# A change to a kernel

A Trainium2 kernel in raw Bass. Each change is traced through the code before it is run; then its result is given, and at the end why.

## The inputs

From the reference program:

~~~python
D_MODEL = 1024
BATCH = 1
SEQ = 512
DEPTH = 2
HEAD_DIM = 64
N_HEADS_A = D_MODEL // HEAD_DIM // 2
N_GROUPS_B = D_MODEL // HEAD_DIM // 2
WIDTH_A = N_HEADS_A * HEAD_DIM
WIDTH_B = N_GROUPS_B * HEAD_DIM
MIX_WIDTH = WIDTH_A + WIDTH_B
MIX_IN_WIDTH = 3 * WIDTH_A + 2 * WIDTH_B
DILATED_PATTERNS = ((128, 1), (512, 4), (2048, 16))
SGU_CHUNK = 128
RWKV_HEADS = D_MODEL // HEAD_DIM
D_DECAY_LORA = 64
D_AAA_LORA = 64
D_MV_LORA = 32
D_GATE_LORA = 160
RWKV_GN_EPS = 64e-5
N_EXPERTS = 16
N_EXPERT_GROUPS = 4
EXPERTS_PER_GROUP = N_EXPERTS // N_EXPERT_GROUPS
TOP_K = 2
D_EXPERT = 256
N_EVEN = (DEPTH + 1) // 2
N_ODD = DEPTH // 2
RMS_EPS = 1e-6
kernel_name = 'hybrid_dilated_sgu_rwkv7_grouped_moe'
~~~

The reference program's inputs, by name, type and shape:

~~~text
x: float32 [1, 512, 1024]
c: float32 [1, 1024]
ada_w: float32 [2, 2, 1024, 3072]
ada_b: float32 [2, 2, 3072]
mix_w_in: float32 [1, 1024, 2560]
mix_w_out: float32 [1, 1024, 1024]
sgu_norm_g: float32 [1, 512]
sgu_w: float32 [1, 8, 128, 128]
sgu_b: float32 [1, 8, 128]
rwkv_mu: float32 [1, 6, 1024]
rwkv_w_rkv: float32 [1, 3, 1024, 1024]
rwkv_w_o: float32 [1, 1024, 1024]
rwkv_w0: float32 [1, 1024]
rwkv_w1: float32 [1, 1024, 64]
rwkv_w2: float32 [1, 64, 1024]
rwkv_a0: float32 [1, 1024]
rwkv_a1: float32 [1, 1024, 64]
rwkv_a2: float32 [1, 64, 1024]
rwkv_v0: float32 [0, 1024]
rwkv_v1: float32 [0, 1024, 32]
rwkv_v2: float32 [0, 32, 1024]
rwkv_g1: float32 [1, 1024, 160]
rwkv_g2: float32 [1, 160, 1024]
rwkv_k_k: float32 [1, 1024]
rwkv_k_a: float32 [1, 1024]
rwkv_r_k: float32 [1, 16, 64]
rwkv_ln_w: float32 [1, 1024]
rwkv_ln_b: float32 [1, 1024]
router_w: float32 [1024, 16]
router_b: float32 [16]
moe_w1: float32 [2, 16, 1024, 256]
moe_w3: float32 [2, 16, 1024, 256]
moe_w2: float32 [2, 16, 256, 1024]
final_norm_g: float32 [1024]
~~~

## The kernel

This version passes the check below. Parts that the changes do not touch are left out, as marked.

~~~python
from contextlib import ExitStack
import concourse.bass as bass
from concourse import mybir
from concourse.alu_op_type import AluOpType as ALU
F32 = mybir.dt.float32
I32 = mybir.dt.int32
ACT = mybir.ActivationFunctionType
AX = mybir.AxisListType.X
P = 128
D = 1024
S = 512
NB = S // P
KC = D // P
HD = 64
NHA = 8
WA = NHA * HD
# ... lines 17 to 22 stand in the diff
NEG = 1e30
MAX_ITEMS = 24
RING = 6
LONG = 2
def bank_plan():
    plan, count = [], {}
    def add(kind, ring="a"):
        plan.append((kind, count.get(kind, 0), ring))
        count[kind] = count.get(kind, 0) + 1
    def norm():
        for c in range(KC):
            add("xTa" if c % 2 else "xTv")
    add("vec")
    add("vec")
    norm()
    add("mod")
# ... lines 39 to 64 stand in the diff
            rwkv_plan(add)
        add("gate")
# ... lines 67 to 76 stand in the diff
        add("gate")
    return plan
# ... lines 79 to 95 left out
        kind = step[0]
# ... lines 97 to 111 left out
        elif kind in ("R", "U", "Y", "dS"):
# ... lines 113 to 119 left out
def scan_steps():
    steps = [("cumulate", 0), ("exponents", 0), ("exponents2", 0), ("scale", 0), ("place", 0)]
    for c in range(KC + 2):
# ... lines 123 to 127 left out
        norm = [(k, c - 2) for k in ("mean", "square", "variance", "rstd", "no step", "output") if c >= 2]
# ... lines 129 to 161 left out
FILLED_TOGETHER = {
    "xT": ("xTa", "xTv"), "mod": ("vec", "mod"), "mixer_in": ("q", "k", "v", "u", "z"),
    "attention": ("score", "pT", "oT"), "gating": ("swT", "mix", "sT"),
    "rwkv_in": ("wl", "al", "gl", "v1", "r1", "k1", "zw", "za", "nrm"),
    "triangles": ("bkT", "bon", "sc", "lo", "X", "Tn", "Tt"), "walk": ("R", "U", "Y", "dS"), "rwkv_out": ("g", "yT"),
# ... lines 167 to 173 stand in the diff
def shared(plan, families, what, sem):
    sems, value = {}, {}
    for family, kinds in families.items():
        count = 0
        for kind, n, _ in plan:
# ... lines 179 to 183 left out
def build(nc, io):
    ctx = ExitStack()
    with ctx:
        def sb(name, shape, dt=F32):
            return ctx.enter_context(nc.sbuf_tensor(name, shape, dt))
        sems = {}
        def sem(name):
            if name not in sems:
                sems[name] = ctx.enter_context(nc.semaphore(name))
            return sems[name]
        arena = sb("arena", [P, 8, 4096])
# ... lines 195 to 198 left out
        HT = area(1, "p (c t) -> p c t", c=KC)
        XN = area(2, "p (b f) -> p b f", b=NB)
        qT = arena[:, 3, 0:2048].rearrange("p (f t) -> p f t", f=4)
        kT = arena[:, 3, 2048:4096].rearrange("p (f t) -> p f t", f=4)
        V0 = arena[:, 4, 0:2048].rearrange("p (b f) -> p b f", b=NB)
        U0 = arena[:, 4, 2048:4096].rearrange("p (b f) -> p b f", b=NB)
# ... lines 205 to 212 stand in the diff
        gz = arena[:, 6:8, :].rearrange("p a n -> p (a n)")[:, 7680:8192]
        WR = sb("WR", [P, 2, KC, 512])
        W2 = sb("W2", [P, 2, 2, D])
# ... lines 216 to 218 left out
        TG = sb("TG", [P, 2, S])
        ident = sb("ident", [P, P])
        ones = sb("ones", [P, P])
        blk = sb("blk", [P, P])
        upper = sb("upper", [P, P])
        w2flat = W2[:, :, :, :].rearrange("p a b c -> p (a b c)")
# ... lines 225 to 230 stand in the diff
        vecB = sb("vecB", [P, 104])
        cact = sb("cact", [P, KC])
        MOD = sb("MOD", [P, NADA, 24])
        GB = sb("GB", [P, D])
        DG = TG[:, :, :].rearrange("p a (b c) -> p (a b) c", c=P)
        ss = sb("ss", [P, NB])
# ... lines 237 to 243 stand in the diff
        RWt = sb("RWt", [P, KC, NEXP])
        rb = sb("rb", [P, NEXP])
# ... lines 246 to 253 left out
        bsT = vecB[:, 96:104]
# ... lines 255 to 272 left out
        def masks(v, link):
            ts, stt = nc.vector.tensor_scalar, nc.vector.scalar_tensor_tensor
            low = tmp[:, 0, :].bitcast(I32)
            v.wait_ge(sem("dist"), 1)
            link(ts(low, DI[:, :], 3, None, ALU.bitwise_and))
            link(ts(MU[:, :], low, 0.0, None, ALU.is_equal))
            link(ts(low, DI[:, :], 15, None, ALU.bitwise_and))
            link(stt(MU[:, :], low, 0.0, MU[:, :], ALU.is_equal, ALU.add))
# ... lines 281 to 287 stand in the diff
            sel = LO[:, 64:128]
            A, B = LO[:, 128:384], LO[:, 384:640]
            rank, m1, m2 = LO[:, 640:704], LO[:, 704:768], LO[:, 768:832]
            at = [1096]
            def small(n):
                at[0] += n
# ... lines 294 to 332 left out
            link(red(s2, b3(B[:, 0:64]), AX, ALU.add))
            link(tt(su, s1, s2, ALU.add))
# ... lines 335 to 340 stand in the diff
            link(ts(nb, tot, 0.0, None, ALU.is_gt))
            for k in range(1, NB):
                link(stt(nb, tot, float(k * P), nb, ALU.is_gt, ALU.add))
# ... lines 344 to 346 left out
            tt(b3(rank), b3(ps[:, 0:64]), base.unsqueeze(1).to_broadcast([P, NB, NEXP]), ALU.add
               ).then_inc(drained["rank"], 1)
# ... lines 349 to 387 left out
        WA2 = w2flat[:, 0:1024]
        BZ = w2flat[:, 1024:2048].rearrange("p (m t) -> p m t", m=2)
# ... lines 390 to 396 stand in the diff
        t1 = arena[:, 1, :].rearrange("p (n j t) -> p n j t", n=8, j=NB)
        Tn = [t1[:, h] for h in range(2)]
# ... lines 399 to 405 left out
        PM = [[wrf[:, (2 * par + h) * 1536:(2 * par + h + 1) * 1536].rearrange("p (j m t) -> p j m t", j=NB, m=3)
# ... lines 407 to 426 left out
        for kind, n, ring in plan:
# ... lines 428 to 431 left out
        filled, full = shared(plan, FILLED_TOGETHER, "filled", sem)
        drained, free = shared(plan, EMPTIED_TOGETHER, "drained", sem)
        def bank(kind, n):
            return PS[:, drained_at[kind, n][0], :]
        def open_bank(pe, kind, n):
            b, before = drained_at[kind, n]
            if before:
                pe.wait_ge(*free(before[0], before[1] + 1))
            return PS[:, b, :]
# ... lines 441 to 443 left out
        for n, kind in ((2, "v1"), (0, "r1"), (1, "k1")):
# ... lines 445 to 455 left out
        def _(sp):
# ... lines 457 to 471 left out
            def ada(L, m):
                n = L * 3 * KC + m
                if n >= 4:
                    sp.wait_ge(sem("ada_step"), n - 3)
                sp.dma_start(aring[:, n % 4, :],
                             io["ada_w"][L // 2, L % 2, (m % KC) * P:(m % KC + 1) * P,
                                         (m // KC) * D:(m // KC + 1) * D]
                             ).then_inc(sem(f"ada_in{n % 4}"), 16)
            def tile(n):
                if n >= 2:
                    k, at = tile_last[n - 2]
# ... lines 483 to 488 left out
            sp.dma_start(X, io["x"][0].rearrange("(b p) f -> p b f", p=P)).then_inc(sem("x_in"), 16)
# ... lines 490 to 493 left out
            for m in range(2 * KC, 3 * KC):
                ada(0, m)
            sp.dma_start(SW, io["sgu_w"][0].rearrange("g i j -> i g j")).then_inc(sem("sw_in"), 16)
            sp.dma_start(gz, io["sgu_norm_g"][0].partition_broadcast(P)).then_inc(sem("gz_in"), 16)
            sp.dma_start(RWt[:, :, :], io["router_w"].rearrange("(c p) e -> p c e", p=P)).then_inc(sem("rw_in"), 16)
            sp.dma_start(rb[:, :], io["router_b"].partition_broadcast(P)).then_inc(sem("rb_in"), 16)
            for m in range(3 * KC):
# ... lines 501 to 511 stand in the diff
                sp.dma_start(xn_dram.rearrange("(b p) f -> p b f", p=P), XN).then_inc(M("rows_out"), 16)
                sp.wait_ge(*full("y", 8 * (layer + 1)))
                sp.wait_ge(M("items"), 1)
                n = sp.value_load(CN[0:1, 0:1], min_val=8, max_val=MAX_ITEMS)
                def load(i, e, slot):
                    w = lambda name: io[name][layer][bass.ds(e, 1)]
# ... lines 518 to 564 left out
            sp.dma_start(WA2[0:HD, :], io["rwkv_w2"][0]).then_inc(sem("wa2_in"), 16)
            sp.dma_start(WA2[HD:P, :], io["rwkv_a2"][0]).then_inc(sem("wa2_in"), 16)
# ... lines 567 to 569 left out
            sp.dma_start(LNW, io["rwkv_ln_w"][0].partition_broadcast(P)).then_inc(sem("ln_in"), 16)
# ... lines 571 to 577 stand in the diff
            moe(1)
            sp.wait_ge(sem("x_done"), 25)
            sp.dma_start(LNW, io["final_norm_g"].partition_broadcast(P)).then_inc(sem("fin_in"), 16)
            for b in range(NB):
                sp.wait_ge(sem("fin"), b + 1)
                sp.dma_start(io["out"][0, b * P:(b + 1) * P, :], XN[:, b, :]).then_inc(sem("out_done"), 16)
            sp.wait_ge(sem("out_done"), 16 * NB)
        @block.gpsimd
        def _(gp):
            done = [0]
            def link(ins):
                done[0] += 1
                ins.then_inc(sem("pool_chain"), 1)
                gp.wait_ge(sem("pool_chain"), done[0])
# ... lines 592 to 618 left out
            def rms(n):
                gp.wait_ge(sem("ms_ready"), n + 1)
                gp.tensor_tensor(rstd[:, :], ms[:, :], mhalf[:, 0:NB], ALU.pow).then_inc(sem("rstd_ready"), 1)
            gp.wait_ge(sem("mhalf_ready"), 1)
            rms(0)
            gp.wait_ge(sem("sw_in"), 16)
# ... lines 625 to 630 stand in the diff
                gp.wait_ge(M("items"), 1)
# ... lines 632 to 673 left out
            gp.wait_ge(sem("blk_ready"), 1)
# ... lines 675 to 680 stand in the diff
            gp.memset(wrf[:, 0:6144], 0.0).then_inc(sem("zeroed"), 1)
# ... lines 682 to 720 left out
        def _(act):
# ... lines 722 to 731 left out
            def hT(n, L):
                for c in range(1, KC, 2):
# ... lines 734 to 737 left out
                    nc.scalar.activation(HT[:, c, :], bank("xTa", k), ACT.Identity, bias=MOD[:, L, c:c + 1],
                                         scale=MOD[:, L, 8 + c:9 + c]).then_inc(drained["xTa"], 1)
            def gate(k):
# ... lines 741 to 754 left out
            for c in range(1, KC, 2):
                nc.scalar.activation(HT[:, c, :], HT[:, c, :], ACT.Identity, bias=MOD[:, 0, c:c + 1],
                                     scale=MOD[:, 0, 8 + c:9 + c]).then_inc(sem("h0_ready"), 1)
            for f in range(4):
                act.wait_ge(*full("k", f + 1))
                nc.scalar.copy(kT[:, f, :], bank("k", f)).then_inc(drained["k"], 1)
            for b in range(NB):
                act.wait_ge(*full("u", b + 1))
                nc.scalar.activation(U0[:, b, :], bank("u", b), ACT.Gelu).then_inc(drained["u"], 1)
            for b in range(NB):
                act.wait_ge(*full("z", b + 1))
                nc.scalar.activation(Z0[:, b, :], bank("z", b), ACT.Gelu).then_inc(drained["z"], 1)
# ... lines 767 to 800 stand in the diff
                L = 2 * layer + 1
                squares(L)
                hT(L, L)
                act.wait_ge(*full("logit", layer + 1))
                nc.scalar.activation(SG[:, :], bank("logit", layer)[:, 0:64], ACT.Sigmoid
                                     ).then_inc(drained["logit"], 1)
# ... lines 807 to 809 left out
                def turned(wait):
                    act.wait_ge(M("tx"), wait)
                    for c in range(4):
                        last = nc.scalar.activation(XgT[:, c, :], PS[:, 0, c * P:(c + 1) * P], ACT.Identity,
                                                    bias=MOD[:, L, c:c + 1], scale=MOD[:, L, 8 + c:9 + c])
# ... lines 815 to 828 left out
            def copy(dst, kind, k, src, func=ACT.Copy):
                act.wait_ge(*full(kind, k + 1))
                nc.scalar.activation(dst, src, func).then_inc(drained[kind], 1)
            def rwkv():
                squares(2)
                hT(2, 2)
                for k in range(8):
                    half, b = k // 4, k % 4
                    copy(V1[:, b, half * 512:half * 512 + 512], "v1", k, bank("v1", k))
                act.wait_ge(*full("wl", 1))
# ... lines 839 to 844 stand in the diff
                def norm(c):
                    act.wait_ge(*free("nrm", c + 1))
                    nc.scalar.activation(RN[c % 2], RN[c % 2], ACT.Sqrt).then_inc(sem("knorm"), 1)
                for c in range(KC):
                    act.wait_ge(*full("zw", c + 1))
                    nc.scalar.activation(SGW[:, c, :], bank("zw", c), ACT.Sigmoid, bias=vecB[:, 48 + c:49 + c]
                                         ).then_inc(drained["zw"], 1)
# ... lines 852 to 854 left out
                    nc.scalar.activation(AR[:, c, :], bank("za", c), ACT.Sigmoid, bias=vecB[:, 56 + c:57 + c]
                                         ).then_inc(drained["za"], 1)
# ... lines 857 to 935 left out
        def _(v):
            done = [0]
            def link(ins):
                done[0] += 1
                ins.then_inc(sem("dve_chain"), 1)
                v.wait_ge(sem("dve_chain"), done[0])
            tt, ts, stt, red = (nc.vector.tensor_tensor, nc.vector.tensor_scalar, nc.vector.scalar_tensor_tensor,
                                nc.vector.tensor_reduce)
            def ada(L, m):
                n = L * 3 * KC + m
                c, third = m % KC, m // KC
                a = acc[:, third * D:(third + 1) * D]
                v.wait_ge(sem(f"ada_in{n % 4}"), 16 * (n // 4 + 1))
                if n == 0:
                    v.wait_ge(sem("c_ready"), 1)
                else:
                    v.wait_ge(sem("ada_step"), n)
                if c == 0:
                    if L:
                        v.wait_ge(*full("mod", L + 1))
                    ts(a, aring[:, n % 4, :], cact[:, 0:1], None, ALU.mult).then_inc(sem("ada_step"), 1)
                else:
                    stt(a, aring[:, n % 4, :], cact[:, c:c + 1], a, ALU.mult, ALU.add).then_inc(sem("ada_step"), 1)
            def mod(k):
                L, cols = (0, (slice(0, 16), slice(16, 24))[k]) if k < 2 else (k - 1, slice(0, 24))
                v.wait_ge(*full("mod", k + 1))
                tt(MOD[:, L, cols], bank("mod", k)[:, cols], vecA[:, 24 * L + cols.start:24 * L + cols.stop], ALU.add
                   ).then_inc(drained["mod"], 1)
                v.wait_ge(*free("mod", k + 1))
                if k != 1:
                    ts(MOD[:, L, 8:16], MOD[:, L, 8:16], 1.0, None, ALU.add).then_inc(sem("mod_ready"), 1)
                else:
                    nc.vector.engine_nop().then_inc(sem("mod_ready"), 1)
# ... lines 969 to 972 left out
            def normed(n):
                for b in range(NB):
                    ts(XN[:, b, :], X[:, b, :], rstd[:, b:b + 1], None, ALU.mult).then_inc(sem("xn"), 1)
            def hT(n, L):
                for c in range(0, KC, 2):
# ... lines 978 to 981 left out
                    ts(HT[:, c, :], bank("xTv", k), MOD[:, L, 8 + c:9 + c], MOD[:, L, c:c + 1], ALU.mult, ALU.add
                       ).then_inc(drained["xTv"], 1)
            def diag(k, L):
                if k:
                    v.wait_ge(*full("gate", 2 * k))
# ... lines 987 to 993 stand in the diff
                    k = 8 * layer + n
                    v.wait_ge(*full("y", k + 1))
                    cols = slice(half * 512, half * 512 + 512)
# ... lines 997 to 1002 stand in the diff
                nc.vector.tensor_copy(dst[:, :], bank("vec", k)[:, 0:104]).then_inc(drained["vec"], 1)
            for m in range(13):
                ada(0, m)
            rms(0, sem("ss_ready"), 4, D)
# ... lines 1007 to 1009 left out
            for c in range(0, KC, 2):
                v.wait_ge(*full("xTv", c // 2 + 1))
                nc.vector.tensor_copy(HT[:, c, :], bank("xTv", c // 2)).then_inc(drained["xTv"], 1)
# ... lines 1013 to 1020 left out
            todo = [(0, m) for m in range(2 * KC, 3 * KC)] + [(L, m) for L in (1, 2, 3) for m in range(3 * KC)]
            def some_ada(n):
                for _ in range(n):
                    ada(*todo.pop(0))
            for f in range(4):
                v.wait_ge(*full("q", f + 1))
                ts(qT[:, f, :], bank("q", f), -(HD ** -0.5), None, ALU.mult).then_inc(drained["q"], 1)
# ... lines 1028 to 1067 stand in the diff
                    if i >= 2:
                        v.wait_ge(*full("oT", i - 1))
                    tt(OB[:, i % 2, :].rearrange("p (h d) -> p h d", h=NHA),
# ... lines 1071 to 1095 stand in the diff
                rms(2 + 2 * layer, sem("ss_ready"), 4 * (L + 1), D)
# ... lines 1097 to 1103 stand in the diff
                    for c in range(4, 8):
                        last = ts(XgT[:, c, :], PS[:, 1, (c - 4) * P:(c - 3) * P], MOD[:, L, 8 + c:9 + c],
# ... lines 1106 to 1108 left out
                v.wait_ge(*free("gate", 2 * (L + 1)))
# ... lines 1110 to 1150 left out
            def rwkv():
# ... lines 1152 to 1318 left out
                for k in range(8):
# ... lines 1320 to 1323 left out
                    cols = slice(half * 512, half * 512 + 512)
# ... lines 1325 to 1335 left out
        def _(pe):
            mm = nc.tensor.matmul
# ... lines 1338 to 1347 left out
            def mod(k):
                out = open_bank(pe, "mod", k)
                for j in (range(16), range(16, 24))[k] if k < 2 else range(24):
                    if j % KC == 0:
                        pe.wait_ge(sem("ada_step"), 3 * KC * max(k - 1, 0) + j + KC)
                    last = mm(out[:, j:j + 1], acc[:, j * P:(j + 1) * P], ones[:, 0:1], start=True, stop=True)
                last.then_inc(filled["mod"], 1)
            def gate(k):
                for half in range(2):
                    out = open_bank(pe, "gate", 2 * k + half)
                    pe.wait_ge(sem("diag"), 8 * k + 4 * half + 4)
# ... lines 1359 to 1385 left out
            for k, r in enumerate((VA, VB)):
                out = open_bank(pe, "vec", k)
                nc.tensor.transpose(out[:, 0:104], r[0:104, :], ident[0:104, 0:104]).then_inc(filled["vec"], 1)
# ... lines 1389 to 1392 left out
            for n, kind in enumerate(("q", "k")):
                tile_ready(pe, n)
                for f in range(4):
                    feats(kind, f, f, n, HT)
            mod(1)
            for n, kind in enumerate(("v", "u", "z")):
# ... lines 1399 to 1468 stand in the diff
                norm_T(L)
                hT_ready(L)
                pe.wait_ge(sem("rw_in"), 16)
                out = open_bank(pe, "logit", layer)
                for b in range(NB):
                    for c in range(KC):
# ... lines 1475 to 1480 stand in the diff
                mm(out[:, 0:(NB + 1) * NEXP], upper[:, :], CHX[:, :], start=True, stop=False)
                for k in range(1, NB + 1):
                    last = mm(out[:, k * NEXP:(NB + 1) * NEXP], ones[:, :], CHX[:, 0:(NB + 1 - k) * NEXP],
                              start=False, stop=(k == NB))
                last.then_inc(filled["rank"], 1)
                out = open_bank(pe, "list", layer)
# ... lines 1487 to 1489 left out
                last.then_inc(filled["list"], 1)
                gate(L)
                for kind in ("gate", "list", "rank", "logit", "xTa", "xTv"):
                    pe.wait_ge(*free(kind, {"gate": 2 * (L + 1), "list": layer + 1, "rank": layer + 1,
# ... lines 1494 to 1530 left out
            def rwkv():
# ... lines 1532 to 1575 left out
                for step in scan_steps():
# ... lines 1577 to 1593 left out
                    elif kind == "scores":
                        _, c, j = step
                        at = slice(c * S + j * P, c * S + (j + 1) * P)
                        outs = [open_bank(pe, "sc", nxt("sc")) for h in range(2)]
                        for m in range(2):
                            for h in range(2):
                                lo = slice(h * HD, (h + 1) * HD)
# ... lines 1601 to 1654 left out
                    elif kind in ("R", "U", "Y", "dS"):
# ... lines 1656 to 1658 left out
                        pm = PM[c % 2]
                        at = slice(j * P, (j + 1) * P)
                        out = open_bank(pe, kind, n)
                        cols = [slice(0, HD), slice(HD, P)]
# ... lines 1663 to 1678 left out
                        elif kind == "Y":
# ... lines 1680 to 1686 left out
                            last.then_inc(filled["Y"], 1)
                        else:
# ... lines 1689 to 1693 left out
                            last.then_inc(filled["dS"], 1)
                pe.wait_ge(sem("g2_in"), 32)
                for k in range(8):
                    half, b = k // 4, k % 4
                    out = open_bank(pe, "g", k)
# ... lines 1699 to 1705 stand in the diff
                    for b in range(NB):
                        last = nc.tensor.transpose(out[:, b * P:(b + 1) * P], V1[:, b, c * P:(c + 1) * P], ident[:, :])
                    last.then_inc(filled["yT"], 1)
                gate(2)
# ... lines 1710 to 1718 left out
def kernel(**inputs):
# ... lines 1720 to 1723 left out
    arrays, io = {}, {}
    for name in _INS:
        a = np.ascontiguousarray(inputs[name])
        arrays[f"in_{name}"] = a
        io[name] = nc.dram_tensor(f"in_{name}", a.shape, mybir.dt.from_np(a.dtype), kind="ExternalInput").ap()
    io["out"] = nc.dram_tensor("out", (1, S, D), F32, kind="ExternalOutput").ap()
# ... lines 1730 to 1732 left out
~~~

## The check

Each version is built for the chip and then run in the instruction-level simulator with its race detector on. The run must end, and the outputs must be finite and agree with the reference within bounds. A version can fail by a data race, a semaphore race, a deadlock, NaN or inf, wrong values, a read of memory that it has not written, or a refusal by the build. The simulator fills memory that was never written with NaN and refuses most reads of bytes that still belong to an earlier tile.

## Change 1, to the kernel above

~~~diff
--- before.py
+++ after.py
@@ -17,6 +17,8 @@
 NEXP, NGRP, EPG, DEXP = 16, 4, 4, 256
 NADA = 4
 SPAN = 128
+PPB = NHA // 2
+NPAIR = NB * PPB
 EPS = 1e-6
 GN_EPS = 64e-5
 KAPPA = float(2.718281828459045 ** -0.5)
@@ -39,26 +41,27 @@
     for kind in ("q", "k", "v", "u", "z"):
         for _ in range(4):
             add(kind)
-        if kind == "k":
+        if kind in ("k", "u"):
             add("mod")
-    add("mod")
-    for n in range(NB * NHA + 3):
-        if n < NB * NHA:
-            add("score")
-        if n >= 2 and n - 2 < NB * NHA:
-            add("pT")
-        if n >= 3:
-            if (n - 3) % NHA == 0:
-                add("o", "b")
-        if n >= 3 and (n - 3) % NHA == NHA - 1:
-            add("oT")
     add("swT")
     add("swT")
-    for b in range(NB):
-        add("mix")
-    for b in range(NB):
-        add("sT")
-    add("mod")
+    for n in range(NPAIR + 3):
+        if n < NPAIR:
+            add("score")
+            add("score")
+        if NB <= n < 2 * NB:
+            add("mix")
+        if n >= 2 and n - 2 < NPAIR:
+            add("pT")
+            add("pT")
+        if n >= 3 and (n - 3) % PPB == 0:
+            add("o", "b")
+        if NB + 2 <= n < 2 * NB + 2:
+            add("sT")
+        if n >= 3 and (n - 3) % PPB == PPB - 1:
+            if n == NPAIR + 2:
+                add("mod")
+            add("oT")
     for layer in range(2):
         if layer == 1:
             norm()
@@ -67,10 +70,10 @@
         add("gate")
         for _ in range(2 * NB):
             add("y")
+        norm()
+        add("logit")
         if layer == 0:
             add("mod")
-        norm()
-        add("logit")
         add("rank")
         add("list")
         add("gate")
@@ -167,7 +170,7 @@
     "route": ("logit", "rank", "list"), "y": ("y",), "gate": ("gate",), "o": ("o",)}
 EMPTIED_TOGETHER = {
     "mod_dve": ("vec", "mod"), "xT_act": ("xTa",), "xT_dve": ("xTv",), "mixer_in_act": ("k", "u", "z"),
-    "mixer_in_dve": ("q", "v"), "mixer_act": ("pT", "oT", "swT", "sT"), "mixer_dve": ("score", "mix"), "o_dve": ("o",),
+    "mixer_in_dve": ("q", "v"), "mixer_act": ("pT", "oT", "swT", "sT"), "mixer_dve": ("score",), "mix_dve": ("mix",), "o_dve": ("o",),
     "rwkv_in_act": ("wl", "al", "gl", "v1", "r1", "zw", "za"), "rwkv_in_dve": ("k1", "nrm"),
     "scan_act": ("bkT", "lo", "X", "Tn", "U", "Y"), "scan_dve": ("bon", "sc", "Tt", "R", "dS"),
     "y_dve": ("g", "y"), "gate_act": ("yT", "gate", "logit"), "route_dve": ("rank", "list")}
@@ -205,8 +208,7 @@
         Z0 = arena[:, 5, 0:2048].rearrange("p (b f) -> p b f", b=NB)
         SW = arena[:, 5, 2048:3072].rearrange("p (g j) -> p g j", g=NHA)
         SWT = arena[:, 5, 3072:4096].rearrange("p (g j) -> p g j", g=NHA)
-        Pb = arena[:, 2, 0:1536].rearrange("p (n s) -> p n s", n=3)
-        PT = arena[:, 2, 1536:3072].rearrange("p (n s) -> p n s", n=3)
+        Pb = arena[:, 2, 0:3072].rearrange("p (n s) -> p n s", n=6)
         OB = arena[:, 2, 3072:4096].rearrange("p (n s) -> p n s", n=2)
         acc = arena[:, 6:8, :].rearrange("p a n -> p (a n)")[:, 0:3072]
         aring = arena[:, 6:8, :].rearrange("p a n -> p (a n)")[:, 3072:7168].rearrange("p (n f) -> p n f", n=4)
@@ -225,6 +227,7 @@
         MA = w2flat[:, 0:512]
         MU = w2flat[:, 512:1024]
         DI = w2flat[:, 1024:1536].bitcast(I32)
+        PT = w2flat[:, 1536:3584].rearrange("p (n s) -> p n s", n=4)
         VA = LO[:, 0:P]
         VB = LO[:, P:2 * P]
         vecA = sb("vecA", [P, 104])
@@ -237,7 +240,7 @@
         ms = sb("ms", [P, NB])
         rstd = sb("rstd", [P, NB])
         mhalf = sb("mhalf", [P, 8])
-        mx = sb("mx", [P, 3])
+        mx = sb("mx", [P, 6])
         den = sb("den", [P, 2, NHA])
         rden = sb("rden", [P, 2, NHA])
         tmp = sb("tmp", [P, 2, 512])
@@ -281,7 +284,7 @@
             link(stt(MU[:, :], DI[:, :], float(SPAN), MU[:, :], ALU.is_le, ALU.add))
             link(stt(MU[:, :], DI[:, :], 0.0, MU[:, :], ALU.is_ge, ALU.mult))
             link(ts(MA[:, :], MU[:, :], 0.0, NEG, ALU.is_equal, ALU.mult))
-        def route(v, link, layer, M):
+        def route(v, link, layer, M, mod):
             tt, ts, stt, red = (nc.vector.tensor_tensor, nc.vector.tensor_scalar, nc.vector.scalar_tensor_tensor,
                                 nc.vector.tensor_reduce)
             G = NB * NGRP
@@ -335,6 +338,8 @@
             link(nc.vector.reciprocal(su, su))
             tt(W12[:, 0, :], s1, su, ALU.mult)
             link(tt(W12[:, 1, :], s2, su, ALU.mult))
+            if layer == 0:
+                mod(4)
             v.wait_ge(*full("rank", layer + 1))
             ps = bank("rank", layer)
             tot = ps[:, 64:64 + NEXP]
@@ -390,7 +395,7 @@
         ST = w2flat[:, 2048:2304].rearrange("p (n f) -> p n f", n=2)
         SD = w2flat[:, 2304:2432]
         G2A = arena[:, 4, 0:1024]
-        G2B = arena[0:32, 4, 1024:2048]
+        G2B = arena[:, 4, 1024:2048]
         LNW = w2flat[:, 0:1024]
         LNB = TWA2[:, :]
         MK = w2flat[:, 3072:3584].bitcast(I32)
@@ -501,11 +506,16 @@
                 ada(1, m)
                 if m % 8 == 3:
                     tile(2 + m // 8)
+            for m in range(4):
+                ada(2, m)
             tile(5)
+            for m in range(4, 12):
+                ada(2, m)
             tile(6)
-            for L in (2, 3):
-                for m in range(3 * KC):
-                    ada(L, m)
+            for m in range(12, 3 * KC):
+                ada(2, m)
+            for m in range(3 * KC):
+                ada(3, m)
             def moe(layer):
                 M = lambda name: moe_sem(layer, name)
                 sp.wait_ge(sem("xn"), NB * (2 * layer + 2))
@@ -571,7 +581,7 @@
             sp.dma_start(LNB, io["rwkv_ln_b"][0].partition_broadcast(P)).then_inc(sem("ln_in"), 16)
             sp.wait_ge(sem("prep_done"), 4)
             sp.dma_start(G2A, io["rwkv_g2"][0, 0:P, :]).then_inc(sem("g2_in"), 16)
-            sp.dma_start(G2B, io["rwkv_g2"][0, P:P + 32, :]).then_inc(sem("g2_in"), 16)
+            sp.dma_start(G2B[0:32, :], io["rwkv_g2"][0, P:P + 32, :]).then_inc(sem("g2_in"), 16)
             sp.wait_ge(*full("Y", NB * KC))
             tile(13)
             tile(14)
@@ -625,6 +635,18 @@
             gp.affine_select(out=SW, in_=SW, compare_op=ALU.is_ge, fill=0.0, base=0,
                              pattern=[[0, NHA], [-1, P]], channel_multiplier=1).then_inc(sem("swm"), 1)
             rms(1)
+            for c in range(KC):
+                n = 2 * 3 * KC + 2 * KC + c
+                a, part = acc[:, 2 * D:3 * D], aring[:, n % 4, :]
+                gp.wait_ge(sem(f"ada_in{n % 4}"), 16 * (n // 4 + 1))
+                if c == 0:
+                    gp.wait_ge(*full("mod", 3))
+                    gp.wait_ge(sem("ada_step"), n)
+                    gp.tensor_scalar(a, part, cact[:, 0:1], None, ALU.mult).then_inc(sem("ada_step"), 1)
+                else:
+                    link(gp.tensor_scalar(part, part, cact[:, c:c + 1], None, ALU.mult))
+                    gp.wait_ge(sem("ada_step"), n)
+                    gp.tensor_tensor(a, a, part, ALU.add).then_inc(sem("ada_step"), 1)
             def moe(layer):
                 M = lambda name: moe_sem(layer, name)
                 rms(2 + 2 * layer)
@@ -675,6 +697,8 @@
             link(gp.memset(NM[:, :], 1.0))
             gp.memset(ST[:, :, :], 0.0).then_inc(sem("zeroed"), 1)
             gp.memset(NM[:, 0:S:P], 0.0).then_inc(sem("blk_ready"), 1)
+            gp.wait_ge(*full("gate", 4))
+            gp.memset(TG[:, 1, :], 0.0).then_inc(sem("gate_rest"), 1)
             gp.wait_ge(sem("levels"), 1)
             gp.wait_ge(*full("k1", 8))
             gp.wait_ge(sem("knorm"), KC)
@@ -767,34 +791,36 @@
                 act.wait_ge(*free("z", b + 1))
                 nc.scalar.activation(OB[:, 0, :], Z0[:, b, :], ACT.Square, accum_out=ss[:, b:b + 1]
                                      ).then_inc(sem("zss_ready"), 1)
-            for n in range(NB * NHA + 3):
-                if n < NB * NHA:
-                    i = n // NHA
-                    act.wait_ge(*free("score", n + 1))
-                    row = Pb[:, n % 3, 0:(i + 1) * P]
-                    nc.scalar.activation(row, row, ACT.Exp, bias=mx[:, n % 3:n % 3 + 1], scale=-1.0
-                                         ).then_inc(sem("probs"), 1)
-                if 2 <= n <= NB * NHA + 1:
-                    m = n - 2
-                    i = m // NHA
-                    act.wait_ge(*full("pT", m + 1))
-                    if m >= 3:
-                        act.wait_ge(sem("pv"), m - 2)
-                    nc.scalar.copy(PT[:, m % 3, 0:(i + 1) * P], bank("pT", m)[:, 0:(i + 1) * P]
-                                   ).then_inc(drained["pT"], 1)
-                if n >= 3 and (n - 3) % NHA == NHA - 1:
-                    i = (n - 3) // NHA
-                    act.wait_ge(*full("oT", i + 1))
-                    nc.scalar.copy(HT[:, 0:4, i * P:(i + 1) * P], bank("oT", i).rearrange("p (c t) -> p c t", c=4)
-                                   ).then_inc(drained["oT"], 1)
             for k in range(2):
                 act.wait_ge(*full("swT", k + 1))
                 nc.scalar.copy(SWT[:, 4 * k:4 * k + 4, :], bank("swT", k).rearrange("p (c t) -> p c t", c=4)
                                ).then_inc(drained["swT"], 1)
-            for b in range(NB):
-                act.wait_ge(*full("sT", b + 1))
-                nc.scalar.copy(HT[:, 4:8, b * P:(b + 1) * P], bank("sT", b).rearrange("p (c t) -> p c t", c=4)
-                               ).then_inc(drained["sT"], 1)
+            for n in range(NPAIR + 3):
+                if n < NPAIR:
+                    i = n // PPB
+                    for k in (2 * n, 2 * n + 1):
+                        act.wait_ge(*free("score", k + 1))
+                        row = Pb[:, k % 6, 0:(i + 1) * P]
+                        nc.scalar.activation(row, row, ACT.Exp, bias=mx[:, k % 6:k % 6 + 1], scale=-1.0
+                                             ).then_inc(sem("probs"), 1)
+                if 2 <= n <= NPAIR + 1:
+                    i = (n - 2) // PPB
+                    for k in (2 * n - 4, 2 * n - 3):
+                        act.wait_ge(*full("pT", k + 1))
+                        if k >= 4:
+                            act.wait_ge(sem("pv"), k - 3)
+                        nc.scalar.copy(PT[:, k % 4, 0:(i + 1) * P], bank("pT", k)[:, 0:(i + 1) * P]
+                                       ).then_inc(drained["pT"], 1)
+                if NB + 2 <= n < 2 * NB + 2:
+                    b = n - NB - 2
+                    act.wait_ge(*full("sT", b + 1))
+                    nc.scalar.copy(HT[:, 4:8, b * P:(b + 1) * P], bank("sT", b).rearrange("p (c t) -> p c t", c=4)
+                                   ).then_inc(drained["sT"], 1)
+                if n >= 3 and (n - 3) % PPB == PPB - 1:
+                    i = (n - 3) // PPB
+                    act.wait_ge(*full("oT", i + 1))
+                    nc.scalar.copy(HT[:, 0:4, i * P:(i + 1) * P], bank("oT", i).rearrange("p (c t) -> p c t", c=4)
+                                   ).then_inc(drained["oT"], 1)
             gate(0)
             def moe(layer):
                 M = lambda name: moe_sem(layer, name)
@@ -839,6 +865,7 @@
                 nc.scalar.activation(TWA[0:HD, :], bank("wl", 0)[0:HD, :], ACT.Tanh).then_inc(drained["wl"], 1)
                 copy(TWA[HD:P, :], "al", 0, bank("al", 0)[HD:P, :])
                 copy(TG[:, 0, :], "gl", 0, bank("gl", 0), ACT.Sigmoid)
+                act.wait_ge(sem("gate_rest"), 1)
                 copy(TG[0:32, 1, :], "gl", 1, bank("gl", 1)[0:32, :], ACT.Sigmoid)
                 for c in range(KC):
                     copy(R1[:, c, :], "r1", c, bank("r1", c))
@@ -987,7 +1014,7 @@
                 for c in range(KC):
                     ts(DG[:, c, :], ident[:, :], MOD[:, L, 16 + c:17 + c], None, ALU.mult
                        ).then_inc(sem("diag"), 1)
-            def residual(layer):
+            def residual(layer, after=None):
                 v.wait_ge(*free("gate", 2 * (2 * layer + 1)))
                 for n in range(8):
                     half, b = n // 4, n % 4
@@ -997,6 +1024,8 @@
                     tt(tmp[:, n % 2, :], bank("y", k), GB[:, cols], ALU.mult).then_inc(drained["y"], 1)
                     v.wait_ge(*free("y", k + 1))
                     tt(X[:, b, cols], X[:, b, cols], tmp[:, n % 2, :], ALU.add).then_inc(sem("x_done"), 1)
+                    if after:
+                        after(n)
             masks(v, link)
             for k, (dst, _) in enumerate(((vecA, VA), (vecB, VB))):
                 v.wait_ge(*full("vec", k + 1))
@@ -1028,40 +1057,54 @@
                 some_ada(2)
             mod(1)
             for f in range(4):
-                some_ada(2)
+                some_ada(3)
                 v.wait_ge(*full("k", f + 1))
             for b in range(NB):
                 v.wait_ge(*full("v", b + 1))
                 nc.vector.tensor_copy(V0[:, b, :], bank("v", b)).then_inc(drained["v"], 1)
-                some_ada(2)
-            for b in range(NB):
-                some_ada(2)
+                some_ada(3)
             mod(2)
+            some_ada(12)
             rms(1, sem("zss_ready"), 4, WA)
             v.wait_ge(sem("gz_in"), 16)
-            for b in range(NB):
-                stt(Z0[:, b, :], Z0[:, b, :], rstd[:, b:b + 1], gz, ALU.mult, ALU.mult).then_inc(sem("zn"), 1)
-            for n in range(NB * NHA + 3):
-                if n < NB * NHA:
-                    i = n // NHA
+            for n in range(NPAIR + 3):
+                if n < NPAIR:
+                    i = n // PPB
                     cols = slice((NB - 1 - i) * P, S)
-                    v.wait_ge(*full("score", n + 1))
-                    if n >= 3:
-                        v.wait_ge(*full("pT", n - 2))
-                        v.wait_ge(sem("probs"), n - 2)
-                    nc.vector.tensor_tensor_reduce(Pb[:, n % 3, 0:(i + 1) * P], bank("score", n)[:, 0:(i + 1) * P],
-                                                   MA[:, cols], 1.0, 3e38, ALU.add, ALU.min, mx[:, n % 3:n % 3 + 1]
-                                                   ).then_inc(drained["score"], 1)
-                if 1 <= n <= NB * NHA:
-                    m = n - 1
-                    i = m // NHA
+                    for k in (2 * n, 2 * n + 1):
+                        v.wait_ge(*full("score", k + 1))
+                        if k >= 6:
+                            v.wait_ge(*full("pT", k - 5))
+                            v.wait_ge(sem("probs"), k - 5)
+                        nc.vector.tensor_tensor_reduce(Pb[:, k % 6, 0:(i + 1) * P],
+                                                       bank("score", k)[:, 0:(i + 1) * P], MA[:, cols], 1.0, 3e38,
+                                                       ALU.add, ALU.min, mx[:, k % 6:k % 6 + 1]
+                                                       ).then_inc(drained["score"], 1)
+                if NB < n <= 2 * NB:
+                    b = n - NB - 1
+                    v.wait_ge(*full("mix", b + 1))
+                    if b >= 2:
+                        v.wait_ge(*full("sT", b - 1))
+                    g = lambda a: a.rearrange("p (h d) -> p h d", h=NHA)
+                    tt(g(tmp[:, b % 2, :]), g(bank("mix", b)), bsT.unsqueeze(2).to_broadcast([P, NHA, HD]), ALU.add
+                       ).then_inc(drained["mix"], 1)
+                if 1 <= n <= NPAIR:
+                    i = (n - 1) // PPB
                     cols = slice((NB - 1 - i) * P, S)
-                    v.wait_ge(sem("probs"), m + 1)
-                    row = Pb[:, m % 3, 0:(i + 1) * P]
-                    nc.vector.tensor_tensor_reduce(row, row, MU[:, cols], 1.0, 0.0, ALU.mult, ALU.add,
-                                                   den[:, i % 2, m % NHA:m % NHA + 1]).then_inc(sem("pm"), 1)
-                if n >= 3 and (n - 3) % NHA == NHA - 1:
-                    i = (n - 3) // NHA
+                    for k in (2 * n - 2, 2 * n - 1):
+                        v.wait_ge(sem("probs"), k + 1)
+                        row = Pb[:, k % 6, 0:(i + 1) * P]
+                        nc.vector.tensor_tensor_reduce(row, row, MU[:, cols], 1.0, 0.0, ALU.mult, ALU.add,
+                                                       den[:, i % 2, k % NHA:k % NHA + 1]).then_inc(sem("pm"), 1)
+                if n < NB:
+                    stt(Z0[:, n, :], Z0[:, n, :], rstd[:, n:n + 1], gz, ALU.mult, ALU.mult).then_inc(sem("zn"), 1)
+                    some_ada(1)
+                elif NB < n <= 2 * NB:
+                    v.wait_ge(*free("mix", b + 1))
+                    v.wait_ge(*free("u", b + 1))
+                    tt(tmp[:, b % 2, :], tmp[:, b % 2, :], U0[:, b, :], ALU.mult).then_inc(sem("sgu_ob"), 1)
+                if n >= 3 and (n - 3) % PPB == PPB - 1:
+                    i = (n - 3) // PPB
                     v.wait_ge(sem("pm"), NHA * (i + 1))
                     link(nc.vector.reciprocal(rden[:, i % 2, :], den[:, i % 2, :]))
                     v.wait_ge(sem("pv"), NHA * (i + 1))
@@ -1071,25 +1114,11 @@
                        bank("o", i).rearrange("p (h d) -> p h d", h=NHA),
                        rden[:, i % 2, :].unsqueeze(2).to_broadcast([P, NHA, HD]), ALU.mult
                        ).then_inc(drained["o"], 1)
-                if todo[0][0] == 2:
-                    some_ada(1)
-            for b in range(NB):
-                v.wait_ge(*full("mix", b + 1))
-                if b < 2:
-                    v.wait_ge(*full("oT", 3 + b))
-                else:
-                    v.wait_ge(*full("sT", b - 1))
-                g = lambda a: a.rearrange("p (h d) -> p h d", h=NHA)
-                tt(g(OB[:, b % 2, :]), g(bank("mix", b)), bsT.unsqueeze(2).to_broadcast([P, NHA, HD]), ALU.add
-                   ).then_inc(drained["mix"], 1)
-                v.wait_ge(*free("mix", b + 1))
-                v.wait_ge(*free("u", b + 1))
-                tt(OB[:, b % 2, :], OB[:, b % 2, :], U0[:, b, :], ALU.mult).then_inc(sem("sgu_ob"), 1)
+            del todo[0:8]
+            diag(0, 0)
             mod(3)
-            diag(0, 0)
-            some_ada(len(todo))
-            residual(0)
-            mod(4)
+            some_ada(8)
+            residual(0, lambda n: some_ada(4 if n < 4 else 0))
             def moe(layer):
                 M = lambda name: moe_sem(layer, name)
                 L = 2 * layer + 1
@@ -1097,7 +1126,7 @@
                 normed(L)
                 hT(L, L)
                 diag(L, L)
-                route(v, link, layer, M)
+                route(v, link, layer, M, mod)
                 n = v.value_load(CN[0:1, 0:1], min_val=8, max_val=MAX_ITEMS)
                 def turned(wait):
                     v.wait_ge(M("tx"), wait)
@@ -1399,70 +1428,77 @@
                 tile_ready(pe, 2 + n)
                 for b in range(NB):
                     rows(kind, b, b, 2 + n, HT)
-            mod(2)
+                if kind == "u":
+                    mod(2)
             pe.wait_ge(*free("q", 4))
             pe.wait_ge(*free("k", 4))
             pe.wait_ge(*free("v", 4))
-            for n in range(NB * NHA + 3):
-                if n < NB * NHA:
-                    i, h = n // NHA, n % NHA
-                    lo = HD * (h % 2)
-                    out = open_bank(pe, "score", n)
+            pe.wait_ge(sem("swm"), 1)
+            for k in range(2):
+                out = open_bank(pe, "swT", k)
+                for c in range(4):
+                    last = nc.tensor.transpose(out[:, c * P:(c + 1) * P], SW[:, 4 * k + c, :], ident[:, :])
+                last.then_inc(filled["swT"], 1)
+            for n in range(NPAIR + 3):
+                if n < NPAIR:
+                    i, pair = n // PPB, n % PPB
                     if n == 0:
                         pe.wait_ge(sem("zss_ready"), 4)
-                    mm(out[:, 0:(i + 1) * P], qT[lo:lo + HD, h // 2, i * P:(i + 1) * P],
-                       kT[lo:lo + HD, h // 2, 0:(i + 1) * P], start=True, stop=True).then_inc(filled["score"], 1)
-                if 2 <= n <= NB * NHA + 1:
-                    m = n - 2
-                    i = m // NHA
-                    out = open_bank(pe, "pT", m)
-                    pe.wait_ge(sem("pm"), m + 1)
-                    for j in range(i + 1):
-                        last = nc.tensor.transpose(out[:, j * P:(j + 1) * P], Pb[:, m % 3, j * P:(j + 1) * P],
+                    outs = [open_bank(pe, "score", 2 * n + hh) for hh in range(2)]
+                    for hh in range(2):
+                        lo = HD * hh
+                        mm(outs[hh][:, 0:(i + 1) * P], qT[lo:lo + HD, pair, i * P:(i + 1) * P],
+                           kT[lo:lo + HD, pair, 0:(i + 1) * P], start=True, stop=True).then_inc(filled["score"], 1)
+                if NB <= n < 2 * NB:
+                    b = n - NB
+                    out = open_bank(pe, "mix", b)
+                    pe.wait_ge(*free("swT", 2))
+                    pe.wait_ge(sem("zn"), b + 1)
+                    for g in range(NHA):
+                        last = mm(out[:, g * HD:(g + 1) * HD], SWT[:, g, :], Z0[:, b, g * HD:(g + 1) * HD],
+                                  start=True, stop=True)
+                    last.then_inc(filled["mix"], 1)
+                if 2 <= n <= NPAIR + 1:
+                    i = (n - 2) // PPB
+                    for k in (2 * n - 4, 2 * n - 3):
+                        out = open_bank(pe, "pT", k)
+                        pe.wait_ge(sem("pm"), k + 1)
+                        for j in range(i + 1):
+                            last = nc.tensor.transpose(out[:, j * P:(j + 1) * P], Pb[:, k % 6, j * P:(j + 1) * P],
+                                                       ident[:, :])
+                        last.then_inc(filled["pT"], 1)
+                if n >= 3:
+                    i = (n - 3) // PPB
+                    for k in (2 * n - 6, 2 * n - 5):
+                        h = k % NHA
+                        out = open_bank(pe, "o", i) if h == 0 else bank("o", i)
+                        pe.wait_ge(*free("pT", k + 1))
+                        for j in range(i + 1):
+                            last = mm(out[:, h * HD:(h + 1) * HD], PT[:, k % 4, j * P:(j + 1) * P],
+                                      V0[:, j, h * HD:(h + 1) * HD], start=(j == 0), stop=(j == i))
+                        last.then_inc(sem("pv"), 1)
+                if NB + 2 <= n < 2 * NB + 2:
+                    b = n - NB - 2
+                    out = open_bank(pe, "sT", b)
+                    pe.wait_ge(sem("sgu_ob"), b + 1)
+                    for c in range(4):
+                        last = nc.tensor.transpose(out[:, c * P:(c + 1) * P], tmp[:, b % 2, c * P:(c + 1) * P],
                                                    ident[:, :])
-                    last.then_inc(filled["pT"], 1)
+                    last.then_inc(filled["sT"], 1)
                 if n >= 3:
-                    m = n - 3
-                    i, h = m // NHA, m % NHA
-                    out = open_bank(pe, "o", i) if h == 0 else bank("o", i)
-                    pe.wait_ge(*free("pT", m + 1))
-                    for j in range(i + 1):
-                        last = mm(out[:, h * HD:(h + 1) * HD], PT[:, m % 3, j * P:(j + 1) * P],
-                                  V0[:, j, h * HD:(h + 1) * HD], start=(j == 0), stop=(j == i))
-                    last.then_inc(sem("pv"), 1)
                     if h == NHA - 1:
+                        if n == NPAIR + 2:
+                            mod(3)
                         out = open_bank(pe, "oT", i)
                         pe.wait_ge(*free("o", i + 1))
                         for c in range(4):
                             last = nc.tensor.transpose(out[:, c * P:(c + 1) * P], OB[:, i % 2, c * P:(c + 1) * P],
                                                        ident[:, :])
                         last.then_inc(filled["oT"], 1)
-            pe.wait_ge(sem("swm"), 1)
-            for k in range(2):
-                out = open_bank(pe, "swT", k)
-                for c in range(4):
-                    last = nc.tensor.transpose(out[:, c * P:(c + 1) * P], SW[:, 4 * k + c, :], ident[:, :])
-                last.then_inc(filled["swT"], 1)
-            for b in range(NB):
-                out = open_bank(pe, "mix", b)
-                pe.wait_ge(*free("swT", 2))
-                pe.wait_ge(sem("zn"), b + 1)
-                for g in range(NHA):
-                    last = mm(out[:, g * HD:(g + 1) * HD], SWT[:, g, :], Z0[:, b, g * HD:(g + 1) * HD],
-                              start=True, stop=True)
-                last.then_inc(filled["mix"], 1)
-            for b in range(NB):
-                out = open_bank(pe, "sT", b)
-                pe.wait_ge(sem("sgu_ob"), b + 1)
-                for c in range(4):
-                    last = nc.tensor.transpose(out[:, c * P:(c + 1) * P], OB[:, b % 2, c * P:(c + 1) * P], ident[:, :])
-                last.then_inc(filled["sT"], 1)
-            mod(3)
             gate(0)
             pe.wait_ge(*free("oT", 4))
             pe.wait_ge(*free("sT", 4))
             out_proj(0, 5)
-            mod(4)
             def moe(layer):
                 M = lambda name: moe_sem(layer, name)
                 L = 2 * layer + 1
@@ -1475,6 +1511,8 @@
                         last = mm(out[:, b * NEXP:(b + 1) * NEXP], HT[:, c, b * P:(b + 1) * P], RWt[:, c, :],
                                   start=(c == 0), stop=(c == KC - 1))
                 last.then_inc(filled["logit"], 1)
+                if layer == 0:
+                    mod(4)
                 out = open_bank(pe, "rank", layer)
                 pe.wait_ge(M("chosen"), 1)
                 pe.wait_ge(sem("moe_consts"), 5)
@@ -1699,7 +1737,7 @@
                     cols = slice(half * 512, half * 512 + 512)
                     at = slice(b * P, (b + 1) * P)
                     mm(out, TG[:, 0, at], G2A[:, cols], start=True, stop=False)
-                    mm(out, TG[0:32, 1, at], G2B[:, cols], start=False, stop=True).then_inc(filled["g"], 1)
+                    mm(out, TG[:, 1, at], G2B[:, cols], start=False, stop=True).then_inc(filled["g"], 1)
                 for c in range(KC):
                     out = open_bank(pe, "yT", c)
                     pe.wait_ge(*free("g", 4 * (c // 4) + 4))
~~~

### Trace

1. Hunks in order, without judgement.
 - Constants `PPB = 4`, `NPAIR = 16`.
 - `bank_plan`: mod 2 moves after u; swT comes before attention; heads go in pairs; mix and sT are interleaved with score and pT; mod 3 sits before the last oT; mod 4 sits after logit.
 - `EMPTIED_TOGETHER`: "mix" gets its own semaphore.
 - `Pb` gets 6 rows, `PT` moves to w2flat 1536:3584, `mx` is 6 wide.
 - `route` gets `mod`. `G2B` covers all partitions.
 - SP: tile and ada order, `G2B[0:32, :]`.
 - Pool: eight ada steps on acc and aring, and a memset of `TG[:, 1, :]` with `gate_rest`.
 - ACT: swT first, pair loop, sT inside it, wait on `gate_rest`.
 - DVE: ada counts, pair loop, mix through `tmp`, `del todo[0:8]`, `residual(…, after)`.
 - PE: the same reordering; the g matmul contracts 128 partitions.

2. Does the plan follow the order of PE's `open_bank` calls? Plan: q, k, mod1, v, u, mod2, z, swT, swT, then per n: score pair, mix, pT pair, (o), sT, (mod), oT. PE runs `mod(2)` after "u", swT before the loop, then the score pair, mix, pT, o and pv, sT, `mod(3)` at n = 19, oT. Afterwards come gate, y, norm, logit, `mod(4)`, rank, list, gate. These agree.

3. Do the shared drain counts follow the plan? "mixer_act" holds pT, oT, swT, sT. ACT does swT twice, then pT, sT, oT per n, as planned. Score and mix now count separately, so DVE draining mix one trip later upsets no count. Closed.

4. Are the ada counts right? `todo` starts with 8 + 72 entries. The q loop takes 8; k and v take 12 + 12 (L = 1); `some_ada(12)` and four singles take L = 2, m 0 to 15; `del todo[0:8]` drops m 16 to 23; then 8 + 16 take L = 3. Pool's n = 48 + 16 + c gives 64 to 71, which are the dropped eight. The total agrees.

5. `ada_step` now has two incrementers. Can one wait be met by different increments? Pool waits `gp.wait_ge(sem("ada_step"), n)` before each incrementing instruction, and DVE's step 72 waits for 72. Each increment is therefore ordered after the previous one. Acc's last third is rewritten only after `full("mod", 3)`, when PE has read L = 1. The in-place scale of `part` is followed by `link`, so the add waits for it. SP refills slot n%4 after step n-4. Closed.

6. `tile(5)` waits for tile 3 (u), and `ada(2, 4)` needs ada_step ≥ 49. DVE reaches step 48 after `mod(2)`, which needs u on PE, and u needs only tile 3. In the v loop DVE's steps go up to m = 23, with tile 4 waiting for the last v matmul; that matmul needs no later DVE step. No cycle here.

7. The g matmul: rows 32 to 127 of `TG[:, 1, :]` are zeroed by Pool after `full("gate", 4)`, when PE's reads of DG for L = 1 are done, and ACT waits for `gate_rest` before it writes rows 0:32. `G2B` rows 32 and up are not loaded by the DMA; V0's copies wrote those bytes on all partitions. What overwrote them later lies in lines left out, so their finiteness is not settled by printed lines.

8. `tmp` under mix: b ≥ 2 waits `full("sT", b - 1)`, so PE has read the slot. Residual writes `tmp` after `free("gate", 2)`, and the gate follows sT on PE. Closed. `Pb` row k%6 waits for pT k-6 filled and `probs` k-5; `PT` slot k%4 waits `pv` k-3. Both cover reuse.

9. Bank waits in the pair loop. The lines that fill `drained_at` are left out. With `RING = 6`, `LONG = 2` and eight banks, and o alone on ring "b", the natural reading is that entry e of ring "a" takes the bank of entry e-6 and that `open_bank` waits for its drain. Ring "a" by trip:
 - n=2: s4 s5 p0 p1
 - n=3: s6 s7 p2 p3
 - n=4: s8 s9 m0 p4 p5
 - n=5: s10 s11 m1 p6 p7
 - n=6: s12 s13 m2 p8 p9 sT0 oT0
 - n=7: s14 s15 m3 p10 p11 sT1

 Early trips: s4 follows swT0; p0 follows s0; s8 follows p0; m0 follows s6. All were drained in earlier trips.

10. n = 5: s11 follows s8 (DVE trip 4), m1 follows s9, p6 follows m0. DVE drains m0 in its trip 5, after scores 10 and 11, which PE issued before p6. No stall. n = 6: s12 follows p5, s13 follows s10, m2 follows s11, p8 follows m1 (DVE trip 6, needing only scores 12 and 13, already issued). sT0 follows p7; oT0 follows s12. All can proceed.

11. n = 7: s14 follows s13, which DVE drains in trip 6. The six entries before s15 are s14, oT0, sT0, p9, p8, m2, so s15 takes the bank of mix 2. Who drains mix 2, and when? DVE drains block `b = n - NB - 1`; b = 2 gives n = 7. In that trip the score block comes first:
 `for k in (2 * n, 2 * n + 1): v.wait_ge(*full("score", k + 1))`, with k = 14 and 15.
 Only then does `v.wait_ge(*full("mix", b + 1))` and the drain follow.

12. Could PE issue score 14 or 15 before that drain? `outs = [open_bank(pe, "score", 2 * n + hh) for hh in range(2)]` opens both banks before either matmul. PE stops at `free("mix", 3)` for s15 with score 14 not issued either. DVE stops at `full("score", 15)` for k = 14, so mix 2 is never drained. Even if score 14 were issued, DVE would still wait for score 15 before the drain.

13. Does another instruction release either wait? Drains of "mix" come only from that one DVE `tt`, and score fills only from that PE matmul. ACT in trip 7 waits `free("score", 15)`, which comes after DVE. Pool's steps touch neither semaphore. DVE and PE each run their own program in order, so neither passes its wait. The cycle does not depend on timing.

14. Later trips are not reached. Mod 4 in `route` matches its place in the plan: PE runs it after logit, DVE before it waits for rank.

15. Weighing. The counts, semaphores and buffers that were checked hold. The g matmul over stale rows is only an open point and comes much later. The PE and DVE cycle at n = 7, s15 on the bank of mix 2 while mix 2 is drained after score 15, is certain under a plain six-bank ring. What remains doubtful is the unprinted bank assignment. The forecast is a deadlock in the attention loop.

Verdict before the run: it deadlocks (chance of passing: 9 in 100).

### Result

The version deadlocked.

~~~text
DeadlockException: Deadlock detected!
simulate(): machine quiescent with 16 timeline(s) still parked — deadlock:
  Core 0: DVE waits for PE, PE waits for DVE.
  The program has branches, so an instruction said to be still to come may never run.
  Core 0: DVE is stuck at I-2920 (EventSemaphore, just before kernel.py:1079): attention_filled (Sem103) is 25 and must be >= 26. PE I-5568 (Matmult, kernel.py:1450) would add 1, but PE is stuck at it; 42 more instructions would add to it.
  Core 0: PE is stuck at I-5568 (Matmult, kernel.py:1450): mix_dve_drained (Sem120) is 2 and must be >= 3. DVE I-2928 (TensorTensor, kernel.py:1089) would add 1, but comes 7 instructions after I-2920, where DVE is stuck; 1 more instruction would add to it.
  Core 0: ACT is stuck at I-1317 (Activation, kernel.py:804): mixer_dve_drained (Sem119) is 14 and must be >= 15. DVE I-10098 (ISA, kernel.py:1079) would add 1, but comes 2 instructions after I-2920, where DVE is stuck; 17 more instructions would add to it.
  Core 0: SP is stu
~~~

## Trying a fix

Steps 11 and 12 found this fault. DVE at kernel.py:1079 needs attention_filled 26, which is score 14; PE at kernel.py:1450 needs mix_dve_drained 3, which is mix 2. A repair must drain the mix of trip n - 1 before DVE waits for the scores of trip n.

~~~diff
--- before.py
+++ after.py
@@ -1069,4 +1069,12 @@
             v.wait_ge(sem("gz_in"), 16)
             for n in range(NPAIR + 3):
+                if NB < n <= 2 * NB:
+                    b = n - NB - 1
+                    v.wait_ge(*full("mix", b + 1))
+                    if b >= 2:
+                        v.wait_ge(*full("sT", b - 1))
+                    g = lambda a: a.rearrange("p (h d) -> p h d", h=NHA)
+                    tt(g(tmp[:, b % 2, :]), g(bank("mix", b)), bsT.unsqueeze(2).to_broadcast([P, NHA, HD]), ALU.add
+                       ).then_inc(drained["mix"], 1)
                 if n < NPAIR:
                     i = n // PPB
@@ -1081,12 +1089,4 @@
                                                        ALU.add, ALU.min, mx[:, k % 6:k % 6 + 1]
                                                        ).then_inc(drained["score"], 1)
-                if NB < n <= 2 * NB:
-                    b = n - NB - 1
-                    v.wait_ge(*full("mix", b + 1))
-                    if b >= 2:
-                        v.wait_ge(*full("sT", b - 1))
-                    g = lambda a: a.rearrange("p (h d) -> p h d", h=NHA)
-                    tt(g(tmp[:, b % 2, :]), g(bank("mix", b)), bsT.unsqueeze(2).to_broadcast([P, NHA, HD]), ALU.add
-                       ).then_inc(drained["mix"], 1)
                 if 1 <= n <= NPAIR:
                     i = (n - 1) // PPB
~~~

PE fills mix b, and sT b - 2 which frees the slot of tmp, in trip n - 1, so the earlier drain needs no score of trip n. Mix has its own drain semaphore, so no count moves. Under the likely six-bank ring every later entry reuses a bank drained in time. The risk is a fault the deadlock hid, chiefly the stale rows of G2B in the g matmul or mod 4 reading acc later; neither looks probable. Chance of passing: 82 in 100.

The patched version passed the check.

The run confirms that the reordered program ends with right values; it was not run on a chip, and the likely bank assignment stays unprinted. The patch cures the cycle. "A repair must drain the mix of trip n - 1" is too wide: only mix 2 stands before a score here. Scores of trips 5 to 8 now queue behind a mix add on DVE.

## Why change 1 failed

The rule that decides is that an engine must not wait for a fill that the filling engine can issue only after a drain placed later in the waiting engine's own program; it comes from the printed waits. Here DVE waits for score 14, and PE opens the bank of score 15 before it issues score 14. Before the change mix ran after the attention loop, so no score was still to be issued when a mix bank waited for its drain. A chip would hang too (not run): the Trainium skill's page "Debugging Trainium Hangs" lists an unsatisfiable set of semaphore waits as a cause.

The trace in hindsight. Steps 11 and 12 decided it, and they hold. One false detail: step 2 has "`mod(3)` at n = 19"; `n == NPAIR + 2` is 18, the last trip. Recounted, the ring predecessors in steps 9 to 11 and the ada total of step 4 hold. Step 9's bank assignment was a reading of left-out lines; the result supports it. Step 7's doubt about stale `G2B` rows is settled for the simulator only: the patched version keeps that matmul and passed with finite outputs.

To carry over. When drains of a new tile kind are interleaved into a loop over a bank ring, find for each opened bank the entry one ring-length earlier, and check that its drain is not placed after a wait for any fill that the opening engine issues only once that bank is open, whether or not the fill goes into that bank.
